# A change to a kernel

A Trainium2 kernel in Tile. Each change is traced through the code before it is run; then its result is given, and at the end why.

## The inputs

From the reference program:

~~~python
D_MODEL = 2048
BATCH = 1
SEQ = 256
DEPTH = 2
SSD_HEADS = 32
SSD_HEAD_DIM = 64
SSD_WIDTH = SSD_HEADS * SSD_HEAD_DIM
SSD_STATE = 128
SSD_GROUPS = 4
SSD_CONV = 4
SSD_CHUNK = 128
SSD_CONV_DIM = SSD_WIDTH + 2 * SSD_GROUPS * SSD_STATE
DT_MIN = 0.001
DT_MAX = 0.1
SB_HEADS = 16
SB_HEAD_DIM = 128
SB_WIDTH = SB_HEADS * SB_HEAD_DIM
SB_BLOCK = 128
IN_DIM = SSD_WIDTH + SSD_CONV_DIM + SSD_HEADS + 3 * SB_WIDTH
MIX_WIDTH = SSD_WIDTH + SB_WIDTH
POOL_WINDOWS = (2, 4, 8, 16)
POOL_GROUP = D_MODEL // len(POOL_WINDOWS)
D_FF = 4 * D_MODEL
EPS = 1e-6
kernel_name = 'hybrid_ssd_stickbreak_pool_trunk'
_drawn_inputs = setup_inputs
def setup_inputs(seed: int = 0) -> dict:
    key = jax.random.key(seed)
    ks = jax.random.split(key, 20)
    ne = (DEPTH + 1) // 2
    no = DEPTH // 2
    f32 = jnp.float32
    def normal(k, shape, s):
        return jax.random.normal(k, shape, f32) * s
    def gain(k, shape):
        return 1.0 + 0.02 * jax.random.normal(k, shape, f32)
    dt0 = jnp.exp(jax.random.uniform(ks[5], (ne, SSD_HEADS), f32, math.log(DT_MIN), math.log(DT_MAX)))
    return {
        'x': normal(ks[0], (BATCH, SEQ, D_MODEL), 1.0),
        'hyb_norm': gain(ks[1], (ne, D_MODEL)),
        'hyb_w_in': normal(ks[2], (ne, D_MODEL, IN_DIM), D_MODEL ** -0.5),
        'ssd_conv_w': normal(ks[3], (ne, SSD_CONV, SSD_CONV_DIM), SSD_CONV ** -0.5),
        'ssd_conv_b': normal(ks[4], (ne, SSD_CONV_DIM), 0.02),
        'ssd_dt_bias': dt0 + jnp.log(-jnp.expm1(-dt0)),
        'ssd_a_log': jnp.log(jax.random.uniform(ks[6], (ne, SSD_HEADS), f32, 1.0, 16.0)),
        'ssd_d': 1.0 + 0.1 * jax.random.normal(ks[7], (ne, SSD_HEADS), f32),
        'ssd_out_norm': gain(ks[8], (ne, SSD_WIDTH)),
        'sb_q_norm': gain(ks[9], (ne, SB_HEAD_DIM)),
        'sb_k_norm': gain(ks[10], (ne, SB_HEAD_DIM)),
        'hyb_w_out': normal(ks[11], (ne, MIX_WIDTH, D_MODEL), MIX_WIDTH ** -0.5),
        'pool_norm': gain(ks[12], (no, D_MODEL)),
        'pool_w': normal(ks[13], (no, len(POOL_WINDOWS), POOL_GROUP, POOL_GROUP), POOL_GROUP ** -0.5),
        'pool_b': normal(ks[14], (no, D_MODEL), 0.02),
        'pool_scale': gain(ks[15], (no, D_MODEL)),
        'mlp_norm': gain(ks[16], (DEPTH, D_MODEL)),
        'mlp_w_up': normal(ks[17], (DEPTH, D_MODEL, D_FF), D_MODEL ** -0.5),
        'mlp_w_down': normal(ks[18], (DEPTH, D_FF, D_MODEL), D_FF ** -0.5),
    }
def setup_inputs(seed=0):
    import zlib
    import numpy as np
    out = dict(_drawn_inputs(seed))
    spreads = {}
    factors = {'ssd_conv_b': 3.349,
     'ssd_out_norm': 4.717,
     'sb_q_norm': 8.0,
     'sb_k_norm': 21.883,
     'pool_norm': 19.87,
     'pool_b': 15.188,
     'pool_scale': 17.9,
     'mlp_norm': 2.772}
    for name, (base, spread) in spreads.items():
        noise = np.random.default_rng([zlib.crc32(name.encode()), seed]).standard_normal(out[name].shape)
        drawn = base * np.exp(spread * noise) if base else spread * noise
        out[name] = __import__('jax').numpy.asarray(drawn.astype(out[name].dtype))
    for name, factor in factors.items():
        out[name] = (out[name] * factor).astype(out[name].dtype)
    return out
~~~

## The kernel

This version passes the check below.

~~~python
from collections import deque
from contextlib import ExitStack
import numpy as np
import concourse.bass as bass
import concourse.tile as tile
from concourse import mybir
from concourse._compat import with_exitstack
F32 = mybir.dt.float32
F32R = mybir.dt.float32r
AF = mybir.ActivationFunctionType
ALU = mybir.AluOpType
AX = mybir.AxisListType
P = 128
T = 256
MT = 2
D = 2048
KT = D // P
EPS = 1e-6
DFF = 8192
FB = 2048
NB = DFF // FB
WINS = (2, 4, 8, 16)
CZ, CX, CB, CC = 0, 2048, 4096, 4608
CQ, CK, CV = 5152, 7200, 9248
P_HYB, P_MLP, P_POOL, P_CW, P_CB, P_ON, P_QN, P_KN = 0, 16, 48, 64, 160, 184, 200, 201
NPRM = 202
K_ID, K_U, K_SL, K_ONE, K_LT = 0, 128, 256, 384, 512
NCST = 640
X_EARLY = ((0, 14), (1, 2), (1, 6), (1, 10))
AHEAD_LOAD = 6
WARM = 2
AHEAD_SPLIT = 3
def plan():
    units = []
    def unit(w, r0, nk, c0, n, kind, arg, src, k0=0, turned=False):
        units.append(dict(w=w, r0=r0, nk=nk, c0=c0, n=n, kind=kind, arg=arg, src=src, k0=k0,
                          turned=turned))
    unit("w_in", 0, KT, CB, 512, "b", None, "h")
    unit("w_in", 0, KT, CC + 256, 288, "c2", None, "h")
    unit("w_in", 0, KT, CC, 256, "c1", None, "h", turned=True)
    for g in range(4):
        for h in range(2):
            unit("w_in", 0, KT, CX + 512 * g + 256 * h, 256, "x", (g, h), "h", turned=True)
        unit("w_in", 0, KT, CZ + 512 * g, 512, "z", g, "h")
    for j in range(4):
        unit("w_in", 0, KT, CK + 512 * j, 512, "k", j, "h")
        unit("w_in", 0, KT, CQ + 512 * j, 512, "q", j, "h")
        unit("w_in", 0, KT, CV + 512 * j, 512, "v", j, "h")
    for c in range(4):
        unit("w_out", 0, 2 * KT, 512 * c, 512, "out", c, "merged")
    for layer in range(2):
        if layer == 1:
            for g in range(4):
                unit("pool_w", 512 * g, 4, 0, 512, "pool", g, "pool", 4 * g)
        for b in range(NB):
            for i in range(8):
                unit("w_up", D * layer, KT, b * FB + 256 * i, 256, "up", (layer, b, i),
                     f"mlp{layer}", turned=True)
            for c in range(4):
                n = 256 if (layer, b, c) == (1, NB - 1, 3) else 512
                for c0 in range(512 * c, 512 * c + 512, n):
                    unit("w_down", DFF * layer + b * FB, KT, c0, n, "down", (layer, b, c), "u")
    steps, off = [], 0
    for u, d in enumerate(units):
        ks = list(range(0, d["nk"], 4 if d["turned"] else 2))
        if u == 0:
            ks = [0, 1, 2, 3] + ks[2:]
        for k, e in zip(ks, ks[1:] + [d["nk"]]):
            steps.append((u, k, e - k, off))
            off += (e - k) * P * d["n"]
    return units, steps
@with_exitstack
def tile_trunk(ctx: ExitStack, tc: tile.TileContext, x_in, xt_in, w_all, prm_in,
               row_in, prow_in, cst_in, pmat_in, out):
    nc = tc.nc
    act, dve, pe, pool = nc.scalar, nc.vector, nc.tensor, nc.gpsimd
    sb = ctx.enter_context(tc.tile_pool(name="sb", bufs=1))
    ps_main = ctx.enter_context(tc.tile_pool(name="psm", bufs=2, space=bass.MemoryType.PSUM))
    ps_bg = ctx.enter_context(tc.tile_pool(name="psb", bufs=4, space=bass.MemoryType.PSUM))
    dram = ctx.enter_context(tc.tile_pool(name="dr", bufs=1, space=bass.MemoryType.DRAM))
    count = [0]
    def new(tag, shape, dt=F32, bufs=1, p=sb):
        count[0] += 1
        return p.tile(shape, dt, tag=tag, name=f"{tag}_{count[0]}", bufs=bufs)
    def slot(i, shape=(P, 2, 4, T), dt=F32R):
        return new(f"st{i}", list(shape), dt)
    def ev():
        return new("ev", [P, MT, 512], bufs=3)
    def t4(n, dt=F32):
        return new("t4", [P, 1036], dt, bufs=5)[:, :n]
    def bank():
        return new("bg", [P, 512], bufs=4, p=ps_bg)
    def v3(ap, a, b):
        return ap.rearrange("p (a b) -> p a b", a=a, b=b)
    x_sb = []
    cst = new("cst", [P, NCST])
    prm = new("prm", [P, NPRM])
    row = new("row", [P, 96])
    ident = cst[:, K_ID : K_ID + P]
    upper = cst[:, K_U : K_U + P]
    ones = cst[:, K_ONE : K_ONE + P]
    less = cst[:, K_LT : K_LT + P]
    def pcol(i):
        return prm[:, i : i + 1]
    def load_x(q):
        m, c = q // 2, slice(D // 2 * (q % 2), D // 2 * (q % 2) + D // 2)
        if q == 0:
            x_sb[:] = [slot(12 + m, (P, D), F32) for m in range(MT)]
        nc.sync.dma_start(x_sb[m][:, c], x_in[m * P : m * P + P, c])
    hT, merged = {}, {}
    u_blk, pT, hM = {}, {}, [{}, {}]
    sources = {"h": hT, "merged": merged, "pool": pT, "mlp0": hM[0], "mlp1": hM[1], "u": u_blk}
    units, steps = plan()
    raws, splits = {}, {}
    done = {"load": 0, "split": 0}
    def load(i):
        u, k, nk, off = steps[i]
        n = units[u]["n"]
        raw = v3(new("raw", [P, 1024], bufs=4)[:, : nk * n], nk, n)
        if u == 0:
            nc.sync.dma_start(
                xt[k // 8][:, k % 8 : k % 8 + nk, :],
                xt_in[k * P : (k + nk) * P, :].rearrange("(k p) n -> p k n", p=P))
        nc.sync.dma_start(
            raw, w_all[off : off + P * nk * n].rearrange("(p k n) -> p k n", p=P, n=n))
        raws[i] = raw
        if u == 0 and k == 8:
            nc.sync.dma_start(cst, cst_in)
            nc.sync.dma_start(row, row_in.partition_broadcast(P))
        if (u, k) in X_EARLY:
            load_x(X_EARLY.index((u, k)))
    def split(i):
        u, k, nk, _ = steps[i]
        n = units[u]["n"]
        raw = raws.pop(i)
        if u == 0:
            for kk in range(k, k + nk):
                if kk % 4 == 0:
                    hx.append(slot(kk // 4))
                put_hi_lo(hx[-1], kk % 4, xt[kk // 8][:, kk % 8], pcol(P_HYB + kk))
                hT[kk] = (hx[-1], kk % 4)
        hi, lo = (v3(new(tag, [P, 1024], F32R, bufs=4)[:, : nk * n], nk, n)
                  for tag in ("hi", "lo"))
        act.activation(hi, raw, AF.Copy)
        dve.tensor_tensor(lo, raw, hi.bitcast(F32), ALU.subtract)
        splits[i] = hi, lo
    def feed(i):
        while done["load"] < min(len(steps), i + 1 + AHEAD_LOAD):
            load(done["load"])
            done["load"] += 1
        while done["split"] < min(len(steps), i + 1 + AHEAD_SPLIT):
            split(done["split"])
            done["split"] += 1
    lane, lane2 = deque(), deque()
    flags = set()
    def advance(q, n):
        while n and q:
            try:
                next(q[0])
                n -= 1
            except StopIteration:
                q.popleft()
    def tick(n=1):
        advance(lane, n)
        advance(lane2, 1)
    def need(test):
        while not test():
            assert lane or lane2
            tick()
    def power(dst, src, mean):
        n = src.shape[-1]
        t = new("pw", [P, 8], bufs=2)[:, :n]
        dve.tensor_scalar(t, src, mean, EPS, ALU.mult, ALU.add)
        pool.tensor_tensor(dst, t, mhalf[:, :n], ALU.pow)
    def put_hi_lo(dst, c, ps, gain=None):
        if gain is None:
            act.activation(dst[:, 0, c], ps, AF.Copy)
            dve.tensor_tensor(dst[:, 1, c], ps, dst[:, 0, c].bitcast(F32), ALU.subtract)
        else:
            act.activation(dst[:, 0, c], ps, AF.Copy, scale=gain)
            dve.scalar_tensor_tensor(dst[:, 1, c], ps, gain, dst[:, 0, c].bitcast(F32),
                                     ALU.mult, ALU.subtract)
    def to_ring(src, tiles, kt0, dst, gain):
        for h in range(2):
            b = bank()
            bv = v3(b, 2, T)
            for c in range(2):
                for m in range(MT):
                    k = 2 * h + c
                    pe.transpose(bv[:, c, m * P : (m + 1) * P],
                                 src(m)[:, k * P : (k + 1) * P], ident)
            if gain is None:
                put_hi_lo(dst, slice(2 * h, 2 * h + 2), bv)
            else:
                for c in range(2):
                    put_hi_lo(dst, 2 * h + c, bv[:, c], pcol(gain + kt0 + 2 * h + c))
            for c in range(2):
                k = 2 * h + c
                tiles[kt0 + k] = (dst, k)
            yield
    rs = {}
    def spread(name):
        r = rs[name]
        dg = v3(t4(2 * P), MT, P)
        for m in range(MT):
            dve.tensor_scalar(dg[:, m], ident, r[:, m : m + 1], None, ALU.mult)
        yield
        b = bank()
        for m in range(MT):
            pe.matmul(b[:, m * P : (m + 1) * P], ones, dg[:, m], start=True, stop=True)
        o = new("rrow", [P, T], bufs=2)
        dve.tensor_copy(o, b[:, :T])
        rs[name, "row"] = o
    def add_halves(dst, ps):
        act.activation(dst, ps[:, :, T:], AF.Copy)
        dve.tensor_tensor(dst, ps[:, :, :T], dst, ALU.add)
    def row2(name):
        return rs[name, "row"][:, None, :].to_broadcast([P, 2, T])
    def norm_chunk(name, c, tiles, slot0, gain):
        if c == 0:
            rs[name, "ss"] = new("ss", [P, MT, 4], bufs=2)
        ss = rs[name, "ss"]
        junk = t4(512)
        for m in range(MT):
            act.activation(junk, x_sb[m][:, 512 * c : 512 * c + 512], AF.Square,
                           accum_out=ss[:, m, c : c + 1])
        if c == 3:
            s = new("sum", [P, MT], bufs=2)
            dve.tensor_reduce(s, ss, AX.X, ALU.add)
            r = new("rstd", [P, MT], bufs=2)
            power(r, s, 1.0 / D)
            rs[name] = r
        yield
        yield
        dst = slot(slot0 + c)
        yield from to_ring(lambda m: x_sb[m][:, 512 * c : 512 * c + 512], tiles, 4 * c, dst, gain)
        if c == 3 and name != "pool":
            yield from spread(name)
    ssd = {}
    def evac(ps, n, r):
        e = ev()
        for m in range(MT):
            act.activation(e[:, m, :n], ps[:, m, :n], AF.Copy, scale=r[:, m : m + 1])
        return e
    def turn(e, n):
        yield
        yield
        xT = v3(t4(n * 259), n, 259)
        for h in range(n // 2):
            b = v3(bank(), 2, T)
            for c in range(2):
                for m in range(MT):
                    k = 2 * h + c
                    pe.transpose(b[:, c, m * P : (m + 1) * P], e[:, m, k * P : (k + 1) * P], ident)
            act.activation(xT[:, 2 * h : 2 * h + 2, 3:], b, AF.Copy)
            yield
        return xT
    def turned(ps):
        xT = v3(t4(2 * 259), 2, 259)
        add_halves(xT[:, :, 3:], ps)
        dve.tensor_tensor(xT[:, :, 3:], xT[:, :, 3:], row2("hyb"), ALU.mult)
        return xT
    def conv(xT, ct0, n, dst):
        dve.memset(xT[:, :, 0:3], 0.0)
        for c in range(n):
            w = P_CW + 4 * (ct0 + c)
            dve.tensor_scalar(dst[:, c], xT[:, c, 3:259], pcol(w + 3), pcol(P_CB + ct0 + c),
                              ALU.mult, ALU.add)
            for i in range(3):
                dve.scalar_tensor_tensor(dst[:, c], xT[:, c, i : i + T], pcol(w + i), dst[:, c],
                                         ALU.mult, ALU.add)
            if c % 2:
                act.activation(dst[:, c - 1 : c + 1], dst[:, c - 1 : c + 1], AF.Silu)
                yield
    def gen_dt(pre):
        e, t, q, da = (ssd["tmp"][:, 1792 + 64 * i : 1856 + 64 * i] for i in range(4))
        act.activation(e, pre, AF.Abs)
        act.activation(e, e, AF.Exp, scale=-1.0)
        dve.tensor_scalar(t, e, 2.0, None, ALU.add)
        dve.reciprocal(t, t)
        dve.tensor_mul(t, t, e)
        dve.tensor_mul(q, t, t)
        dve.tensor_scalar(e, q, 1.0 / 17.0, None, ALU.mult)
        for i in range(15, 1, -2):
            dve.scalar_tensor_tensor(e, e, 1.0 / i, q, ALU.add, ALU.mult)
        dve.scalar_tensor_tensor(e, e, 1.0, t, ALU.add, ALU.mult)
        dve.tensor_scalar(t, pre, 0.0, None, ALU.max)
        dt = new("dt", [P, 64])
        dve.scalar_tensor_tensor(dt, e, 2.0, t, ALU.mult, ALU.add)
        ea = new("dt_a", [P, 32])
        act.activation(ea, row[:, 32:64], AF.Exp)
        for c in range(MT):
            dve.scalar_tensor_tensor(da[:, 32 * c : 32 * c + 32], dt[:, 32 * c : 32 * c + 32],
                                     -1.0, ea, ALU.mult, ALU.mult)
        for _ in range(5):
            yield
        b = bank()
        pe.matmul(b[:, 0:64], upper, da, start=True, stop=True)
        pe.matmul(b[:, 64:96], ones, da[:, 0:32], start=True, stop=True)
        acs = new("acs", [P, 64])
        dve.tensor_copy(acs, b[:, 0:64])
        eac = new("eac", [P, 32])
        act.activation(eac, b[:, 32:64], AF.Exp)
        dte = new("dte", [P, 32])
        dve.tensor_tensor(dte, b[:, 64:96], acs[:, 0:32], ALU.subtract)
        act.activation(dte, dte, AF.Exp)
        yield
        yield
        b = bank()
        pe.transpose(b[:64, 0:P], acs, ident)
        at = t4(P)[:64]
        dve.tensor_copy(at, b[:64, 0:P])
        ssd.update(dt=dt, acs=acs, eac=eac, dte=dte)
        yield
        yield
        nc.sync.dma_start(scr, at)
        load_decay(0)
        ssd["scr"] = scr
    def gen_b(e):
        xT = yield from turn(e, 4)
        yield from conv(xT, 16, 4, ssd["bc"][:, 0:4])
        yield
        yield
        b = bank()
        for g in range(4):
            pe.transpose(b[:, g * P : (g + 1) * P], ssd["bc"][:, g, 0:P], ident)
        bt = v3(ssd["tmp"][:, 0:512], 4, P)
        act.activation(bt, v3(b, 4, P), AF.Copy)
        ssd["bt"] = bt
        yield
    scr = new("scr", [64, P], p=dram)
    def load_decay(g):
        r = slot(5 + g % 2, (P, MT, 8, P), F32)
        for c in range(MT):
            nc.sync.dma_start(
                r[:, c], scr[32 * c + 8 * g : 32 * c + 8 * g + 8, :].partition_broadcast(P))
        ssd["r", g] = r
    def bc8(ap, n):
        return ap[:, :, None].to_broadcast([P, 8, n])
    def gen_c2(e):
        xT = yield from turn(e, 2)
        yield from conv(xT, 22, 2, ssd["bc"][:, 6:8])
    def gen_xa(g, xT):
        ssd["xc", g] = v3(t4(1024), 4, T)
        yield from conv(xT, 4 * g, 2, ssd["xc", g][:, 0:2])
    def gen_x(g, xT):
        xc = ssd["xc", g]
        yield from conv(xT, 4 * g + 2, 2, xc[:, 2:4])
        if g < 3:
            load_decay(g + 1)
        while "scr" not in ssd:
            yield
        for _ in range(6):
            yield
        dt, acs, bc = ssd["dt"], ssd["acs"], ssd["bc"]
        xdt = v3(t4(1024), MT, 512)
        y = v3(t4(1024), MT, 512)
        for m in range(MT):
            b = bank()
            for c in range(4):
                pe.transpose(b[:, c * P : (c + 1) * P], xc[:, c, m * P : (m + 1) * P], ident)
            h0 = 32 * m + 8 * g
            dve.tensor_tensor(v3(xdt[:, m], 8, 64), v3(b, 8, 64), bc8(dt[:, h0 : h0 + 8], 64),
                              ALU.mult)
            dve.tensor_tensor(v3(y[:, m], 8, 64), v3(b, 8, 64),
                              bc8(row[:, 64 + 8 * g : 72 + 8 * g], 64), ALU.mult)
            yield
        r = ssd["r", g]
        cb = v3(ssd["tmp"][:, 1536:1792], MT, P)
        b = bank()
        for c in range(MT):
            pe.matmul(b[:, c * P : (c + 1) * P], bc[:, g, c * P : (c + 1) * P],
                      bc[:, 4 + g, c * P : (c + 1) * P], start=True, stop=True)
        dve.tensor_tensor(cb, v3(b[:, : 2 * P], MT, P),
                          upper[:, None, :].to_broadcast([P, MT, P]), ALU.mult)
        for c in range(MT):
            for h in range(8):
                i = 32 * c + 8 * g + h
                dve.tensor_scalar(r[:, c, h], r[:, c, h], acs[:, i : i + 1], 0.0,
                                  ALU.subtract, ALU.min)
            act.activation(r[:, c], r[:, c], AF.Exp)
            dve.tensor_tensor(r[:, c], r[:, c],
                              cb[:, c][:, None, :].to_broadcast([P, 8, P]), ALU.mult)
            yield
            yield
        xe = ssd["tmp"][:, 512:1024]
        dve.tensor_tensor(v3(xe, 8, 64), v3(xdt[:, 0], 8, 64),
                          bc8(ssd["dte"][:, 8 * g : 8 * g + 8], 64), ALU.mult)
        yield
        for c in range(MT):
            b = bank()
            for h in range(8):
                pe.matmul(b[:, 64 * h : 64 * h + 64], r[:, c, h], xdt[:, c, 64 * h : 64 * h + 64],
                          start=True, stop=True)
            dve.tensor_tensor(y[:, c], y[:, c], b, ALU.add)
            yield
        b = bank()
        pe.matmul(b, ssd["bt"][:, g], xe, start=True, stop=True)
        st = ssd["tmp"][:, 1024:1536]
        act.activation(st, b, AF.Copy)
        yield
        yield
        b = bank()
        pe.matmul(b, bc[:, 4 + g, P:T], st, start=True, stop=True)
        dve.tensor_tensor(v3(xe, 8, 64), v3(b, 8, 64), bc8(ssd["eac"][:, 8 * g : 8 * g + 8], 64),
                          ALU.mult)
        dve.tensor_tensor(y[:, 1], y[:, 1], xe, ALU.add)
        ssd["y", g] = y
        yield
    def gen_z(g, zs):
        while ("y", g) not in ssd:
            yield
        yield
        y = ssd["y", g]
        dve.tensor_mul(y, y, zs)
        ss = new("gss", [P, MT], bufs=2)
        for m in range(MT):
            act.activation(zs[:, m], y[:, m], AF.Square, accum_out=ss[:, m : m + 1])
        r = new("grs", [P, MT], bufs=2)
        power(r, ss, 1.0 / 512)
        for m in range(MT):
            dve.tensor_scalar(y[:, m], y[:, m], r[:, m : m + 1], None, ALU.mult)
        yield
        yield
        dst = slot(8 + g)
        yield from to_ring(lambda m: y[:, m], merged, 4 * g, dst, P_ON)
    at = {}
    def gen_qk(kind, j, e):
        junk = v3(t4(1024), 8, P)
        ss = new("qss", [P, 8], bufs=2)
        r = new("qrs", [P, 8], bufs=2)
        ev8 = e.rearrange("p m (h d) -> p (m h) d", d=P)
        act.activation(junk, ev8, AF.Square)
        dve.tensor_reduce(ss, junk, AX.X, ALU.add)
        power(r, ss, 1.0 / P)
        dve.tensor_tensor(ev8, ev8, bc8(r, P), ALU.mult)
        yield
        yield
        yield
        dst = v3(t4(1024), 4, T)
        for h in range(2):
            b = v3(bank(), 2, T)
            for c in range(2):
                for m in range(MT):
                    k = 2 * h + c
                    pe.transpose(b[:, c, m * P : (m + 1) * P], e[:, m, k * P : (k + 1) * P], ident)
            act.activation(dst[:, 2 * h : 2 * h + 2], b, AF.Copy,
                           scale=at["qscale"] if kind == "q" else pcol(P_KN))
            yield
        at[kind, j] = dst
    def gen_sc(j):
        while ("q", j) not in at:
            yield
        yield
        qT, kT, cr = at["q", j], at["k", j], at["cr"]
        hl = slot(12, (P, 2, 2, 512), F32R)
        tmp = slot(13, (P, 4, 512), F32)
        LB = new("att_b", [P, 3, 512])
        m2 = less[:, None, :].to_broadcast([P, 2, P])
        m4 = less[:, None, :].to_broadcast([P, 4, P])
        def diag(a, i):
            if i < 2:
                a = v3(a, 2, T)[:, :, 0:P]
                dve.tensor_tensor(a, a, m2, ALU.mult)
            else:
                a = v3(a, 4, P)
                dve.tensor_tensor(a, a, m4, ALU.mult)
        def scores(i):
            tc.keep_in_program_order(
                act.preload_act_table_set("natural_log_exp_and_others"))
            b = bank()
            if i == 2:
                for h in range(4):
                    pe.matmul(b[:, h * P : (h + 1) * P], kT[:, h, P:T], qT[:, h, P:T],
                              start=True, stop=True)
            else:
                for h in range(2):
                    pe.matmul(b[:, h * T : (h + 1) * T], kT[:, 2 * i + h, 0:P], qT[:, 2 * i + h],
                              start=True, stop=True)
            l, sp, w = tmp[:, i % 2], tmp[:, 2 + i % 2], hl[:, int(i < 2)]
            act.activation(l, b, AF.Abs)
            act.activation(l, l, AF.Exp, scale=-1.0)
            act.activation(l, l, AF.Ln, bias=1.0)
            dve.scalar_tensor_tensor(sp, b, 0.0, l, ALU.max, ALU.add)
            dve.scalar_tensor_tensor(LB[:, i], b, 0.0, l, ALU.min, ALU.subtract)
            diag(sp, i)
            act.activation(w[:, 0], sp, AF.Copy)
            dve.tensor_tensor(w[:, 1], sp, w[:, 0].bitcast(F32), ALU.subtract)
        def between(i):
            b = bank()
            w = hl[:, int(i < 2)]
            pe.matmul(b, cr[:, 0], w[:, 0], start=True, stop=False)
            pe.matmul(b, cr[:, 0], w[:, 1], start=False, stop=i == 2)
            if i < 2:
                for h in range(2):
                    pe.matmul(v3(b, 2, T)[:, :, P:T], cr[:, 1],
                              v3(hl[:, 0, h], 4, P)[:, 2 * i : 2 * i + 2],
                              start=False, stop=h == 1)
            dve.tensor_tensor(LB[:, i], LB[:, i], b, ALU.subtract)
            act.activation(LB[:, i], LB[:, i], AF.Exp)
            diag(LB[:, i], i)
        scores(2)
        yield
        scores(0)
        yield
        yield
        yield
        between(2)
        yield
        between(0)
        yield
        scores(1)
        yield
        yield
        yield
        yield
        between(1)
        yield
        yield
        at["w", j] = LB
        flags.add(("sc", j))
    def gen_av(j, v):
        yield
        W = at["w", j]
        dst = slot(4 + j)
        for i in range(2):
            b = v3(bank(), 2, T)
            for h in range(2):
                hh = 2 * i + h
                pe.matmul(b[:, h], v[:, 0, hh * P : (hh + 1) * P], W[:, i, h * T : (h + 1) * T],
                          start=True, stop=False)
                pe.matmul(b[:, h, P:T], v[:, 1, hh * P : (hh + 1) * P],
                          W[:, 2, hh * P : (hh + 1) * P], start=False, stop=True)
            put_hi_lo(dst, slice(2 * i, 2 * i + 2), b)
            for h in range(2):
                merged[16 + 4 * j + 2 * i + h] = (dst, 2 * i + h)
            yield
    def gen_u(i, ea, eb, base):
        yield
        act.activation(eb, ea, AF.Square)
        if i % 2 == 0:
            pl["u"] = slot(base + i // 2)
        dst, c = pl["u"], 2 * (i % 2)
        put_hi_lo(dst, slice(c, c + 2), eb)
        for h in range(2):
            u_blk[2 * i + h] = (dst, c + h)
    pl = {}
    def add_bias(cs):
        for m in range(MT):
            dve.tensor_tensor(x_sb[m][:, cs], x_sb[m][:, cs], pl["bias"][:, cs], ALU.add)
        yield
    def gen_win(g, w):
        pm, rc = pl["mat"], pl["cnt"]
        yield
        yield
        yield
        yield
        bs = [bank(), bank()]
        for h in range(2):
            pe.matmul(bs[0], pm[:, 3 * g], w[h][:, 0], start=h == 0, stop=h == 1)
        for h in range(2):
            pe.matmul(bs[1], pm[:, 3 * g + 1], w[h][:, 0], start=h == 0, stop=False)
        for h in range(2):
            pe.matmul(bs[1], pm[:, 3 * g + 2], w[h][:, 1], start=False, stop=h == 1)
        cs = slice(512 * g, 512 * g + 512)
        for m in range(MT):
            t = t4(512)
            dve.scalar_tensor_tensor(t, bs[m], rc[:, 2 * g + m : 2 * g + m + 1],
                                     pl["scale"][:, cs], ALU.mult, ALU.mult)
            dve.tensor_tensor(x_sb[m][:, cs], x_sb[m][:, cs], t, ALU.add)
        lane2.append(norm_chunk("mlp1", g, hM[1], 8, P_MLP + 16))
        yield
    def finish(u, ps):
        d = units[u]
        kind, arg = d["kind"], d["arg"]
        if kind in ("c1", "c2", "b", "x", "z", "q", "k", "v"):
            need(lambda: "hyb" in rs)
            r = rs["hyb"]
        if kind == "c2":
            pre = new("dt_pre", [P, 64])
            for m in range(MT):
                dve.scalar_tensor_tensor(pre[:, 32 * m : 32 * m + 32], ps[:, m, 256:288],
                                         r[:, m : m + 1], row[:, 0:32], ALU.mult, ALU.add)
            e = evac(ps, 256, r)
            lane2.append(gen_dt(pre))
            lane.append(gen_c2(e))
        elif kind == "c1":
            need(lambda: ("hyb", "row") in rs)
            lane.append(conv(turned(ps), 20, 2, ssd["bc"][:, 4:6]))
        elif kind == "b":
            ssd["bc"] = slot(4, (P, 8, T), F32)
            ssd["tmp"] = slot(7, (P, 2048), F32)
            lane.append(gen_b(evac(ps, 512, r)))
        elif kind == "x":
            lane.append((gen_xa, gen_x)[arg[1]](arg[0], turned(ps)))
        elif kind == "z":
            zs = ev()
            for m in range(MT):
                act.activation(zs[:, m], ps[:, m], AF.Silu, scale=r[:, m : m + 1])
            lane2.append(gen_z(arg, zs))
        elif kind in ("q", "k"):
            lane.append(gen_qk(kind, arg, evac(ps, 512, r)))
            if kind == "q":
                lane2.append(gen_sc(arg))
        elif kind == "v":
            v = v3(t4(1024), MT, 512)
            for m in range(MT):
                act.activation(v[:, m], ps[:, m], AF.Copy, scale=r[:, m : m + 1])
            lane2.append(gen_av(arg, v))
        elif kind in ("out", "down"):
            c = arg if kind == "out" else arg[2]
            cs = slice(d["c0"], d["c0"] + d["n"])
            for m in range(MT):
                dve.tensor_tensor(x_sb[m][:, cs], x_sb[m][:, cs], ps[:, m, : d["n"]], ALU.add)
                if kind == "down" and arg[:2] == (1, NB - 1):
                    eng = nc.sync if m == 0 else nc.scalar
                    eng.dma_start(out[m * P : m * P + P, cs], x_sb[m][:, cs])
            if kind == "out":
                lane.append(norm_chunk("mlp0", c, hM[0], 0, P_MLP))
            elif arg[:2] == (0, NB - 1):
                if c == 0:
                    mat = slot(6, (P, 12 * P), F32)
                    nc.sync.dma_start(mat, pmat_in[:, : 12 * P])
                    pl["mat"] = slot(7, (P, 12, P))
                    act.activation(pl["mat"], v3(mat, 12, P), AF.Copy)
                    pl["cnt"] = new("cnt", [P, 8])
                    nc.sync.dma_start(pl["cnt"], pmat_in[:, 12 * P :])
                    pl["bias"], pl["scale"] = (slot(4 + i, (P, D), F32) for i in range(2))
                    for i, name in enumerate(("bias", "scale")):
                        nc.sync.dma_start(
                            pl[name], prow_in[:, D * i : D * i + D].partition_broadcast(P))
                    for i in range(4):
                        q = slice(512 * i, 512 * i + 512)
                        dve.tensor_mul(pl["bias"][:, q], pl["bias"][:, q], pl["scale"][:, q])
                lane.append(norm_chunk("pool", c, pT, 0, P_POOL))
                lane.append(add_bias(cs))
        elif kind == "pool":
            need(lambda: "pool" in rs)
            w = [v3(t4(1024, F32R), MT, 512) for _ in range(2)]
            r = rs["pool"]
            for m in range(MT):
                rm = r[:, m : m + 1]
                act.activation(w[0][:, m], ps[:, m], AF.Copy, scale=rm)
                dve.scalar_tensor_tensor(w[1][:, m], ps[:, m], rm, w[0][:, m].bitcast(F32),
                                         ALU.mult, ALU.subtract)
            lane.append(gen_win(arg, w))
        elif kind == "up":
            layer, b, i = arg
            name = f"mlp{layer}"
            need(lambda: (name, "row") in rs)
            e = ev()
            ea, eb = v3(e[:, 0], 2, T), v3(e[:, 1], 2, T)
            add_halves(ea, ps)
            dve.scalar_tensor_tensor(ea, ea, 0.0, row2(name), ALU.max, ALU.mult)
            lane.append(gen_u(i, ea, eb, ((4, 8), (0, 4))[layer][b % 2]))
    act.dma_start(prm, prm_in)
    act.preload_act_table_set("silu_and_others")
    mhalf = new("mhalf", [P, 8])
    pool.memset(mhalf, -0.5)
    wt = new("ev", [P, MT, 512], bufs=3)
    dve.memset(wt[:, 0], 0.0)
    wb = bank()
    for _ in range(WARM):
        pe.matmul(wb, wt[:, 0, :P], wt[:, 0], start=True, stop=True)
    xt = [slot(8 + i, (P, 8, T), F32) for i in range(2)]
    hx, late = [], []
    def startup():
        ss = new("ss", [P, MT, 4], bufs=2)
        for q in range(4):
            m, h = q // 2, q % 2
            c = slice(D // 2 * h, D // 2 * h + D // 2)
            act.activation(x_sb[m][:, c], x_sb[m][:, c], AF.Square,
                           accum_out=ss[:, m, h : h + 1])
            yield
        sm = new("sum", [P, MT], bufs=2)
        dve.tensor_tensor(sm, ss[:, :, 0], ss[:, :, 1], ALU.add)
        r = new("rstd", [P, MT], bufs=2)
        power(r, sm, 1.0 / D)
        rs["hyb"] = r
        yield
        qs = new("qscale", [P, 1])
        dve.tensor_scalar(qs, pcol(P_QN), P ** -0.5, None, ALU.mult)
        at["qscale"] = qs
        ct = new("cr", [P, 2, P], F32R)
        act.activation(ct, v3(cst[:, K_SL : K_SL + 2 * P], 2, P), AF.Copy)
        at["cr"] = ct
        lane2.append(spread("hyb"))
        finish(0, late.pop())
    kind_ticks = {"x": 2, "z": 2, "pool": 4}
    i = 0
    for u, d in enumerate(units):
        n, nk, src, k0 = d["n"], d["nk"], sources[d["src"]], d["k0"]
        ps = ps_main.tile([P, MT, 512], F32, tag="acc", name=f"acc_{u}")
        if d["kind"] == "up" and d["arg"][1] > 0 and d["arg"][2] == 0:
            need(lambda: len(u_blk) == 16)
            u_blk.clear()
        while i < len(steps) and steps[i][0] == u:
            k, n2 = steps[i][1:3]
            feed(i)
            hi, lo = splits.pop(i)
            if u == 1 and k == 4:
                lane.append(startup())
            if d["kind"] == "out" and d["arg"] == 0 and k == 16:
                need(lambda: ("sc", 3) in flags)
                for q in range(4):
                    load_x(q)
            need(lambda: all(k0 + k + kk in src for kk in range(n2)))
            for kk in range(n2):
                t, c = src[k0 + k + kk]
                first, last = k + kk == 0, k + kk == nk - 1
                if d["turned"]:
                    for f in range(2):
                        fs = slice(f * P, f * P + P)
                        pe.matmul(ps[:, f].rearrange("p (h t) -> p h t", h=2), hi[:, kk, fs],
                                  t[:, :, c], start=first, stop=False)
                        pe.matmul(ps[:, f, :T], lo[:, kk, fs], t[:, 0, c], start=False, stop=last)
                    continue
                parts = [(m, h) for m in range(MT) for h in range(3)]
                if u == 0:
                    parts.sort(key=lambda mh: mh[1] == 2)
                for m, h in parts:
                    pe.matmul(ps[:, m, :n], t[:, h % 2, c, m * P : (m + 1) * P],
                              (hi, hi, lo)[h][:, kk], start=first and h == 0, stop=last and h == 2)
            tick(kind_ticks.get(d["kind"], 1))
            i += 1
        if u == 0:
            late.append(ps)
        else:
            finish(u, ps)
    assert not lane and not lane2
def _constants():
    i = np.arange(P)
    cst = np.zeros((P, NCST), np.float32)
    cst[:, K_ID : K_ID + P] = np.eye(P)
    cst[:, K_U : K_U + P] = i[:, None] <= i[None, :]
    cst[:, K_SL : K_SL + P] = i[:, None] > i[None, :]
    cst[:, K_ONE : K_ONE + P] = 1.0
    cst[:, K_LT : K_LT + P] = i[:, None] < i[None, :]
    t = np.arange(T)
    pm = np.zeros((12, P, P), np.float32)
    rc = np.zeros((P, 8), np.float32)
    for g, win in enumerate(WINS):
        lag = t[None, :] - t[:, None]
        cnt = np.minimum(t + 1, win)
        w = ((lag >= 0) & (lag < win)) - np.eye(T) * cnt
        pm[3 * g], pm[3 * g + 1], pm[3 * g + 2] = w[:P, :P], w[:P, P:], w[P:, P:]
        rc[:, 2 * g], rc[:, 2 * g + 1] = 1.0 / cnt[:P], 1.0 / cnt[P:]
    return cst, np.concatenate([pm.transpose(1, 0, 2).reshape(P, 12 * P), rc], axis=1)
def kernel(**inputs):
    import concourse.bacc as _bacc
    from concourse.bass_utils import run_bass_kernel_spmd as _run
    f = {n: np.ascontiguousarray(a) for n, a in inputs.items()}
    def cols(a):
        return np.asarray(a).reshape(-1, P).T
    cw = f["ssd_conv_w"].reshape(4, 24, P).transpose(2, 1, 0).reshape(P, 96)
    prm = np.concatenate(
        [cols(f["hyb_norm"]), cols(f["mlp_norm"]), cols(f["pool_norm"]), cw,
         cols(f["ssd_conv_b"]), cols(f["ssd_out_norm"]), cols(f["sb_q_norm"]),
         cols(f["sb_k_norm"])], axis=1)
    row = np.concatenate([f["ssd_dt_bias"], f["ssd_a_log"], f["ssd_d"]], axis=1)
    prow = np.concatenate([f["pool_b"], f["pool_scale"]], axis=1)
    cst, pmat = _constants()
    ws = {"w_in": f["hyb_w_in"], "w_out": f["hyb_w_out"], "w_up": f["mlp_w_up"],
          "w_down": f["mlp_w_down"], "pool_w": f["pool_w"]}
    ws = {n: a.reshape(-1, a.shape[-1]) for n, a in ws.items()}
    units, steps = plan()
    u, _, nk, off = steps[-1]
    w_all = np.empty(off + nk * P * units[u]["n"], np.float32)
    for u, k, nk, off in steps:
        d = units[u]
        r, n = d["r0"] + k * P, d["n"]
        w_all[off : off + P * nk * n].reshape(P, nk, n)[:] = ws[d["w"]][
            r : r + nk * P, d["c0"] : d["c0"] + n].reshape(nk, P, n).transpose(1, 0, 2)
    arrays = {
        "x_in": f["x"][0], "xt_in": f["x"][0].T, "w_all": w_all, "prm_in": prm, "row_in": row,
        "prow_in": prow, "cst_in": cst, "pmat_in": pmat,
    }
    arrays = {n: np.ascontiguousarray(a) for n, a in arrays.items()}
    nc = _bacc.Bacc("TRN2", target_bir_lowering=False, num_devices=1)
    args = [nc.dram_tensor(n, a.shape, mybir.dt.from_np(a.dtype), kind="ExternalInput").ap()
            for n, a in arrays.items()]
    args.append(nc.dram_tensor("out", (T, D), F32, kind="ExternalOutput").ap())
    with tile.TileContext(nc) as tc:
        tile_trunk(tc, *args)
    r = _run(nc, [arrays], core_ids=[0])
    return r.results[0]["out"].reshape(1, T, D)
~~~

## The check

Each version is built for the chip and then run in the instruction-level simulator with its race detector on. The run must end, and the outputs must be finite and agree with the reference within bounds. A version can fail by a data race, a semaphore race, a deadlock, NaN or inf, wrong values, a read of memory that it has not written, or a refusal by the build. The simulator fills memory that was never written with NaN and refuses most reads of bytes that still belong to an earlier tile. Tile gives a tile its slot at its first write; tiles of one tag take their slots in the order in which the code first writes them, while other ready work may be reordered; a deadlock over slots is found when the kernel is built.

## Change 1, to the kernel above

~~~diff
--- before.py
+++ after.py
@@ -541,9 +541,11 @@
         if i % 2 == 0:
             pl["u"] = slot(base + i // 2)
         dst, c = pl["u"], 2 * (i % 2)
-        put_hi_lo(dst, slice(c, c + 2), eb)
+        w = dst.rearrange("p l c (a m) -> p l c m a", m=MT)
+        v = eb.rearrange("p c (m a) -> p c m a", m=MT)
+        put_hi_lo(w, slice(c, c + 2), v)
         for h in range(2):
-            u_blk[2 * i + h] = (dst, c + h)
+            u_blk[2 * i + h] = (w, c + h)
     pl = {}
     def add_bias(cs):
         for m in range(MT):
@@ -719,7 +721,8 @@
                 if u == 0:
                     parts.sort(key=lambda mh: mh[1] == 2)
                 for m, h in parts:
-                    pe.matmul(ps[:, m, :n], t[:, h % 2, c, m * P : (m + 1) * P],
+                    side = t[:, h % 2, c, m] if src is u_blk else t[:, h % 2, c, m * P : (m + 1) * P]
+                    pe.matmul(ps[:, m, :n], side,
                               (hi, hi, lo)[h][:, kk], start=first and h == 0, stop=last and h == 2)
             tick(kind_ticks.get(d["kind"], 1))
             i += 1
~~~

### Trace

1. The diff, in order.
- `gen_u`: adds `w`, a view of slot `dst` (`[P,2,4,T]`, F32R), and `v`, a view of `eb`. `put_hi_lo` now gets the views, and `u_blk` stores `(w, c + h)` instead of `(dst, c + h)`.
- Main loop: names `side`, the stationary operand, which becomes `t[:, h % 2, c, m]` when `src is u_blk` and stays the old slice otherwise.
- Tags, slot sizes, DMAs, PSUM tiles and yields are untouched.

2. Address map of `w`. A `dst` partition row holds 2·4·256 elements: l steps 1024, c steps 256, token steps 1. `"p l c (a m) -> p l c m a"` with m=2 splits the token position as 2a+m, so `w` is `[P,2,4,2,128]` with steps 1024, 256, 1, 2. The largest offset is 1024+768+1+254=2047, the last element of the row. Nothing leaves the slot, and no later dim crosses partitions.

3. Address map of `v`. `"p c (m a) -> p c m a"` splits T=256 as m·128+a, giving `[P,2,2,128]` with steps 256, 128, 1. Note the order: (a m) on the destination, (m a) on the source. Is that a mismatch? The assignment goes by view index: `w[.., m, a] = v[.., m, a]`, so token 128m+a lands at position 2a+m. Token 0 goes to 0, token 1 to 2, token 127 to 254, token 128 to 1, token 255 to 255. This is a bijection, so each of the 256 positions is written once.

4. The reader. `t[:, h % 2, c, m]` fixes l, c and m, leaving `[P,128]` with step 2 from position m. For m=0 it yields positions 0,2,…,254, tokens 0..127; for m=1 positions 1,3,…,255, tokens 128..255. Column a of the stationary is token 128m+a, which `ps[:, m, :n]` expects in partition a. The permutation is undone exactly, for the hi and lo planes alike.

5. Can a reader get the wrong indexing? `sources["u"]` is `u_blk`, and `u_blk.clear()` keeps the same dictionary, so the identity test holds in every block. Only "down" units have src "u", and they are not turned, so the turned branch never sees a five-dim view. For "merged", "pool" and "mlp" units, and for the "h" units that are not turned, the old slice runs on old four-dim tiles.

6. Coverage over trips. At i=0, c=0 writes c 0..1 in both planes and entries 0,1; i=1 has c=2 and writes c 2..3 of the same `pl["u"]`, with a fresh view of it, entries 2,3. At i=7 the slot is `base+3`, c=2, entries 14,15. `need(lambda: all(k0 + k + kk in src ...))` holds the down steps until the entry exists, and it is set after both `put_hi_lo` instructions are issued. Every byte read has a writer.

7. Operand legality of the writes. `act.activation(dst[:, 0, c], ps, AF.Copy)` has both sides `[P,2,2,128]`: a partition dim plus three free dims. The subtract on VectorE has output and in1 with steps 256,1,2, and in0 collapsible. The Trainium skill's scalar-operand page gives this instruction family three 3-D patterns, and its SBUF page counts partitions separately as active channels, so three free dims fit. `.bitcast(F32)` is from F32R at equal width, so a step of 2 needs no regrouping. Both SBUF inputs start at partition 0, so the different-quadrant hang does not arise.

8. Alignment: m=1 starts 4 bytes in, and 4-byte elements need only element alignment by the SBUF page. Moving operand and PSUM output are unchanged and contiguous.

9. Is a step-2 F32R stationary legal? The range given for a weight column step is −1023 to 1024, but that concerns fast weight load, which excludes fp32. For F32R the Trainium skill states neither a unit-step demand nor an exemption, so a build refusal here stays open. Rounding is unaffected: both planes are still produced by writes into F32R views.

10. Ordering. `w` is a view of the tile `dst`, so accesses through it are tracked on that tile. ScalarE hi, VectorE lo reading hi, then TensorE is the same dependency chain. Slot reuse 8..11 against 4..7 (or 0..3 and 4..7) follows the same first-write order, since the first write of each slot is still the ScalarE hi write. No new PSUM access appears.

11. Weighing: layout and inverse agree, coverage is full, and dependencies are unchanged. The riskiest new access is the step-2 F32R stationary; `side = t[:, h % 2, c, m]` closes its values, though its legality rests only on the general operand form. Forecast: pass, with a build refusal as the residual risk.

Verdict before the run: it passes the check (chance of passing: 80 in 100).

### Result

The version passed the check. It also gave the right result on a Trainium2 chip.

## Why change 1 passed

A near version was refused by the build:

~~~text
AssertionError: matmul: the stationary operand (lhsT) lowers to [[2048, 128], [8, 32], [1, 4]], which must be a [K, M] pattern with exactly one free dimension (got 3 dims including the partition dim); slice or rearrange lhsT so its free dims merge (the compiler back end: "RHS AP can only have one free dimension")
  line 788, in kernel: tile_trunk(tc, *args)
  line 726, in tile_trunk: pe.matmul(ps[:, m, :n], side,
~~~

From that version to this one:

~~~diff
--- before.py
+++ after.py
@@ -542,9 +542,8 @@
             pl["u"] = slot(base + i // 2)
         dst, c = pl["u"], 2 * (i % 2)
-        w = dst.rearrange("p l c (a m b) -> p l c m a b", a=32, m=MT, b=4)
-        v = eb.rearrange("p c (m a b) -> p c m a b", m=MT, a=32, b=4)
+        w = dst.rearrange("p l c (a m) -> p l c m a", m=MT)
+        v = eb.rearrange("p c (m a) -> p c m a", m=MT)
+        put_hi_lo(w, slice(c, c + 2), v)
         for h in range(2):
-            act.activation(w[:, 0, c + h], v[:, h], AF.Copy)
-            dve.tensor_tensor(w[:, 1, c + h], v[:, h], w[:, 0, c + h].bitcast(F32), ALU.subtract)
             u_blk[2 * i + h] = (w, c + h)
     pl = {}
~~~

The place where it could most easily have broken is the stationary operand of the "down" matmuls, `t[:, h % 2, c, m]`. With `"p l c (a m) -> p l c m a"` and m=MT, fixing l, c and m leaves one free dimension: 128 elements at step 2 from position m. The near version split the token axis as `(a m b)` with a=32, b=4. Its slice kept a at step 8 and b at step 1, which cannot merge, and the build printed exactly that: `[[2048, 128], [8, 32], [1, 4]]`, "must be a [K, M] pattern with exactly one free dimension". The rule comes from the message. A step other than 1 is accepted, since this version built and ran right on the chip.

The values hold because write and read use the same map: `w[.., m, a] = v[.., m, a]` puts token 128m+a at position 2a+m, and the slice for m returns token 128m+a as column a, the row `ps[:, m, :n]` expects. The 256 positions are each written once. Only "down" units have source "u", so `src is u_blk` selects the new slice exactly where the new view is stored.

The trace in hindsight. Steps 4 and 9 bear on the outcome: step 4 found the slice to be `[P,128]` with step 2, one free dimension, and step 9 asked whether that step is legal but left a refusal open. The trace did not state the one-free-dimension rule that the near version's message gives. The build and the right chip result settle the doubt for this step-2 F32R stationary, and also the four-dim writes of step 7. Step 7 rested on a guess: it carried "three 3-D patterns" over to the `tensor_tensor` subtract, though the page says this of `s3s3d3_tt`; its count of three free dims is right. Recounted, largest offset 2047, positions 0..255 and entries 14,15 all stand. One clause of step 5 is false: the "mlp" units are all built with `turned=True`, so they take the turned branch with `t[:, :, c]` and `t[:, 0, c]`, and the old slice never runs for them. The verdict does not rest on that clause.

To carry over. When a re-laid-out tile feeds a matmul's stationary operand, reduce the slice to [step, count] pairs and check that its free dims merge into one, then check that the write and read maps invert each other.
